# A change to a kernel

A Trainium2 kernel in Tile for eight cores. Each change is traced through the code before it is run; then its result is given, and at the end why.

## The inputs

From the reference program:

~~~python
D_MODEL = 1024
BATCH = 1
SEQ = 256
DEPTH = 2
GRID_W = 64
CTX_LEN = 256
CHUNK = 128
ROWS_PER_CHUNK = CHUNK // GRID_W
A_GROUPS = 4
A_DIM = 128
A_WIDTH = A_GROUPS * A_DIM
B_HEADS = 4
B_DIM = 128
B_WIDTH = B_HEADS * B_DIM
MIX_WIDTH = A_WIDTH + B_WIDTH
REC_HEADS = 8
REC_DK = 128
REC_DV = 128
REC_WIDTH = REC_HEADS * REC_DV
SCAN_CHUNK = 64
D_FF = 2816
N_EXPERTS = 8
TOP_K = 2
D_EXPERT = 3584
EPS = 1e-6
F_FLOOR = 1e-30
kernel_name = 'hybrid_fourier_gmlp_hgrn2_moe_dit'
_drawn_inputs = setup_float32
def setup_float32(seed: int = 0) -> dict:
    key = jax.random.key(0)
    ks = jax.random.split(key, 24)
    n_even = (DEPTH + 1) // 2
    n_odd = DEPTH // 2
    def nrm(k, shape, scale):
        return jax.random.normal(k, shape, jnp.float32) * scale
    def gain(k, shape, noise=0.02):
        return 1.0 + nrm(k, shape, noise)
    return {
        'x': nrm(ks[0], (BATCH, SEQ, D_MODEL), 1.0),
        'c': nrm(ks[1], (BATCH, D_MODEL), 1.0),
        'ctx': nrm(ks[2], (BATCH, CTX_LEN, D_MODEL), 1.0),
        'c_ctx': nrm(ks[3], (D_MODEL,), 1.0),
        'w_ada': nrm(ks[4], (DEPTH, D_MODEL, 6 * D_MODEL), 0.5 * D_MODEL ** -0.5),
        'b_ada': nrm(ks[5], (DEPTH, 6 * D_MODEL), 0.02),
        'norm_mix': gain(ks[6], (DEPTH, D_MODEL)),
        'norm_ffn': gain(ks[7], (DEPTH, D_MODEL)),
        'norm_out': gain(ks[8], (D_MODEL,)),
        'w_in_even': nrm(ks[9], (n_even, D_MODEL, A_WIDTH + 2 * B_WIDTH), D_MODEL ** -0.5),
        'gmlp_w': nrm(ks[10], (n_even, B_HEADS, CHUNK, CHUNK), 0.5 * CHUNK ** -0.5),
        'gmlp_b': gain(ks[11], (n_even, B_HEADS, CHUNK)),
        'w_out_even': nrm(ks[12], (n_even, MIX_WIDTH, D_MODEL), MIX_WIDTH ** -0.5),
        'w_in_odd': nrm(ks[13], (n_odd, D_MODEL, 5 * REC_WIDTH), D_MODEL ** -0.5),
        'rec_lb': gain(ks[14], (n_odd, 2, REC_WIDTH), 0.1),
        'rec_norm': gain(ks[15], (n_odd, REC_WIDTH)),
        'w_out_odd': nrm(ks[16], (n_odd, REC_WIDTH, D_MODEL), REC_WIDTH ** -0.5),
        'ffn_w1': nrm(ks[17], (n_even, D_MODEL, D_FF), D_MODEL ** -0.5),
        'ffn_w3': nrm(ks[18], (n_even, D_MODEL, D_FF), D_MODEL ** -0.5),
        'ffn_w2': nrm(ks[19], (n_even, D_FF, D_MODEL), D_FF ** -0.5),
        'router_w': nrm(ks[20], (n_odd, D_MODEL, N_EXPERTS), D_MODEL ** -0.5),
        'moe_w1': nrm(ks[21], (n_odd, N_EXPERTS, D_MODEL, D_EXPERT), D_MODEL ** -0.5),
        'moe_w3': nrm(ks[22], (n_odd, N_EXPERTS, D_MODEL, D_EXPERT), D_MODEL ** -0.5),
        'moe_w2': nrm(ks[23], (n_odd, N_EXPERTS, D_EXPERT, D_MODEL), D_EXPERT ** -0.5),
    }
def setup_float32(seed=0):
    import zlib
    import numpy as np
    out = dict(_drawn_inputs(seed))
    spreads = {}
    factors = {'ctx': 8.0,
     'c_ctx': 8.0,
     'norm_mix': 6.547,
     'norm_ffn': 10.754,
     'norm_out': 9.193,
     'gmlp_b': 6.526,
     'rec_norm': 25.106}
    for name, (base, spread) in spreads.items():
        noise = np.random.default_rng([zlib.crc32(name.encode()), seed]).standard_normal(out[name].shape)
        drawn = base * np.exp(spread * noise) if base else spread * noise
        out[name] = jnp.asarray(drawn.astype(out[name].dtype))
    for name, factor in factors.items():
        out[name] = (out[name] * factor).astype(out[name].dtype)
    return out
def setup_inputs():
    return {k: jnp.asarray(v).astype(jnp.bfloat16) for k, v in setup_float32(0).items()}
~~~

## The kernel

This version passes the check below. Parts that the changes do not touch are left out, as marked.

~~~python
from contextlib import ExitStack
import numpy as np
import ml_dtypes
import concourse.bass as bass
from concourse import mybir
from concourse.dve_ops import TENSOR_TENSOR_REDUCE
AF = mybir.ActivationFunctionType
ALU = mybir.AluOpType
BF = mybir.dt.bfloat16
F32 = mybir.dt.float32
G8 = [list(range(8))]
EPS = 1e-6
CORES = ("core_a", "core_b", "hbm")
GRP = ("core_b", "hbm")
DBG = None
def input_shard_spec():
    return {
        "w_ada": (None, None, CORES),
        "b_ada": (None, CORES),
        "gmlp_w": (None, GRP, None, None),
        "gmlp_b": (None, GRP, None),
        "rec_norm": (None, CORES),
        "ffn_w1": (None, None, CORES),
        "ffn_w3": (None, None, CORES),
        "ffn_w2": (None, CORES, None),
        "moe_w1": (None, None, None, CORES),
        "moe_w3": (None, None, None, CORES),
        "moe_w2": (None, None, CORES, None),
    }
def _consts():
# ... lines 31 to 40 left out
    for bwd in (False, True):
        seg = np.zeros((8, 128, 128))
        msk = np.zeros((8, 128, 128))
        for li, h in enumerate((64, 32, 16, 8, 4, 2, 1)):
            for blk in range(0, 128, 2 * h):
                m = blk + h
                lo, hi = range(blk, m), range(m, m + h)
                if not bwd:
                    for q in hi:
                        seg[li, m : q + 1, q] = 1
                    for s in lo:
                        seg[li, s + 1 : m, s] = 1
                    msk[li, blk:m, m : m + h] = 1
                else:
                    for q in lo:
                        seg[li, q:m, q] = 1
# ... lines 57 to 87 left out
def kernel(tc, ins, outs):
    nc = tc.nc
    V, S, P, T = nc.vector, nc.scalar, nc.gpsimd, nc.tensor
# ... lines 91 to 95 left out
    LM, WSZ = L0 + 57344, 15360
# ... lines 97 to 99 left out
    ):
        cur = {}
        class Arena:
            def __init__(self, lo, hi):
                self.p, self.hi = lo, hi
            def __call__(self, shape, dt, name):
                n = int(np.prod(shape[1:])) * (2 if dt == BF else 4)
                n = (n + 31) // 32 * 32
                t = sb.tile(list(shape), dt, name=name, offset=self.p)
                self.p += n
                assert self.p <= self.hi, (name, self.p, self.hi)
                return t
        def psf(shape, name):
            t = ps.tile([128, 512], F32, name=name, tag="b")
            n = int(np.prod(shape[1:]))
            v = t[: shape[0], :n]
            if len(shape) == 3:
                v = v.rearrange("p (a b) -> p a b", a=shape[1])
            elif len(shape) == 4:
                v = v.rearrange("p (a b c) -> p a b c", a=shape[1], b=shape[2])
            return v
        def psb(shape, name):
            t = ps.tile([128, 1024], BF, name=name, tag="b")
            n = int(np.prod(shape[1:]))
            v = t[: shape[0], :n]
            if len(shape) == 3:
                v = v.rearrange("p (a b) -> p a b", a=shape[1])
            return v
        junk_ps = ps.tile([128, 512], F32, name="junk_ps", tag="j", bufs=1)
        def warm(n, dep, rhs, bank=None):
            m, w = dep.free_size(), rhs.free_size()
            for _ in range(n):
                T.matmul((bank or junk_ps)[:m, :w], lhsT=dep, rhs=rhs, start=True, stop=True)
        def dbg(name, ap):
            if DBG is not None:
                DBG(nc, name, ap)
        pers = Arena(PERS, L0)
        la = Arena(L0, LM)
        lb = Arena(LM, F0)
        fa = Arena(F0, F0 + 35840)
        RQ = 35840
        fe = Arena(F0 + 35840, 212800)
        fh = Arena(212800 - 16384, 212800)
        fg = Arena(F0 + 35840, 212800)
        def bc(ap, shape):
            return ap.broadcast_to(list(shape))
        SYNC = mybir.DependencyInfo(mybir.DependencyClass.Sync, mybir.DependencyReason.DATA)
        gates = {}
        def load(dst, src, gate=None, eng=None):
            i = (eng or nc.sync).dma_start(out=dst, in_=src)
            if gate is not None:
                tc.add_manual_dep(i.ins, gates[gate].ins.name, SYNC, reason="after the exchange")
            return i
        xs = []
        for nm in ("x", "ctx"):
            xt = la([128, 2, 1024], BF, "in_" + nm)
            load(xt[:], ins[nm][0].rearrange("(a p) c -> p a c", p=128))
            xs.append(xt)
        cv = la([16, 128], BF, "cv")
        load(cv[0:8, :], ins["c"][0].rearrange("(k p) -> k p", p=128), eng=nc.scalar)
        load(cv[8:16, :], ins["c_ctx"][:].rearrange("(k p) -> k p", p=128), eng=nc.scalar)
        misc = pers([128, 5, 128], BF, "misc")
        load(misc[:], c_misc[:, :].rearrange("p (a b) -> p a b", a=5), eng=nc.scalar)
        pid = nc.sync.partition_id()
        grp = pid % 4
        dve_pid = nc.vector.partition_id()
        strm = dve_pid // 4
        sel = la([128, 320], BF, "sel")
        load(sel[:], c_sel[bass.ds(pid, 1)].rearrange("o p c -> (o p) c"))
        vecs = la([128, 128], BF, "vecs")
        V.memset(vecs[:], 0.0)
        load(vecs[32:44, :], ins["b_ada"][:, :].rearrange("l (j p) -> (l j) p", p=128), eng=nc.scalar)
        S.preload_act_table_set("silu_and_others")
        load(vecs[64:80, :], ins["norm_mix"][:, :].rearrange("l (k p) -> (l k) p", p=128), eng=nc.scalar)
        load(vecs[80:96, :], ins["norm_ffn"][:, :].rearrange("l (k p) -> (l k) p", p=128), eng=nc.scalar)
        load(vecs[96:104, :], ins["norm_out"][:].rearrange("(k p) -> k p", p=128), eng=nc.scalar)
        load(vecs[104:105, :], ins["rec_norm"][:, :], eng=nc.scalar)
        ident, ones, prx = misc[:, 0, :], misc[:, 1, :], misc[:, 2, :]
        iota = misc[:, 3:5, :].rearrange("p a b -> p (a b)")
        wada = [la([128, 8, 768], BF, "wada0")]
        def load_ada(l, gate=None):
            for h in range(2):
                load(
                    wada[l][:, h * 4 : h * 4 + 4, :],
                    ins["w_ada"][l].rearrange("(k p) c -> p k c", p=128)[:, h * 4 : h * 4 + 4, :],
                    gate,
                )
        load_ada(0)
        win = la([128, 8, 3, 128], BF, "win")
        def load_win(part, gate=None):
            load(
                win[:, :, part, :],
                ins["w_in_even"][0][:, bass.ds(grp * 128 + part * 512, 128)].rearrange("(k p) c -> p k c", p=128),
                gate,
            )
        load_win(2)
        dft = lb([128, 1280], BF, "dft")
        gw = lb([128, 128], BF, "gw")
        gb = lb([1, 128], BF, "gb")
        load(dft[:], c_dft[:, :])
        load(gw[:], ins["gmlp_w"][0, 0])
        load(gb[:], ins["gmlp_b"][0])
        wout = la([128, 8, 1024], BF, "wout")
        wada.append(la([128, 8, 768], BF, "wada1"))
# ... lines 204 to 206 left out
        wodd = fa([128, 8, 5, 128], BF, "wodd")
        gla = fa([128, 4352], BF, "gla")
        wodd2 = fa([128, 8, 128], BF, "wodd2")
        rw = pers([128, 8, 8], BF, "rw")
        e8 = pers([8, 16], BF, "e8")
        w13 = [sb.tile([128, 8, 960], BF, name=f"w13_{e}", offset=L0 + e * WSZ) for e in range(8)]
        def load_w13(e, gate=None, parts=(0, 1)):
            for i, nm in enumerate(("moe_w1", "moe_w3")):
                if i in parts:
                    load(w13[e][:, :, 512 * i : 512 * i + 448], ins[nm][0, e].rearrange("(k p) c -> p k c", p=128), gate)
        w2 = []
        def load_w2(e, gate=None, parts=(0, 1)):
            if 0 in parts:
                off = W2M + e * 8192 if e < 4 else L0 + (e - 4) * WSZ
                w2.append(sb.tile([128, 4, 1024], BF, name=f"w2_{e}", offset=off))
                P.memset(w2[e][64:128, 3, :], 0.0)
                load(w2[e][:, 0:3, :], ins["moe_w2"][0, e, 0:384].rearrange("(k p) c -> p k c", p=128), gate)
            if 1 in parts:
                load(w2[e][0:64, 3, :], ins["moe_w2"][0, e, 384:448], gate if parts == (1,) else None)
        def loads_moe():
            load_w2(0, "y3", parts=(0,))
        def loads_moe2():
            load_w2(0, "cm", parts=(1,))
            load_w2(1)
            load_w2(2)
            load_w13(5)
            load_w2(3)
        def loads_mixer():
            load_win(1, "snd0")
            load_win(0)
            for h in range(2):
                load(
                    wout[:, h * 4 : h * 4 + 4, :],
                    ins["w_out_even"][0].rearrange("(k p) c -> p k c", p=128)[:, h * 4 : h * 4 + 4, :],
                )
        def loads_ffn():
            load(fw1[:], ins["ffn_w1"][0].rearrange("(k p) c -> p k c", p=128), "a2a1")
            load(fw3[:], ins["ffn_w3"][0].rearrange("(k p) c -> p k c", p=128))
            load(fw2[:, 0:2, :], ins["ffn_w2"][0, 0:256].rearrange("(k p) c -> p k c", p=128))
            load(fw2[0:96, 2, :], ins["ffn_w2"][0, 256:352])
        def loads_odd():
            load_ada(1, "f0")
            for part in (2, 3, 4, 0, 1):
                load(
                    wodd[:, :, part, :],
                    ins["w_in_odd"][0][:, bass.ds(pid * 128 + part * 1024, 128)].rearrange("(k p) c -> p k c", p=128),
                )
            load(gla[:], c_gla[:, :])
            load_w13(0, parts=(0,))
        def loads_wodd2():
            load(
                wodd2[:],
                ins["w_out_odd"][0][:, bass.ds(pid * 128, 128)].rearrange("(k p) c -> p k c", p=128),
                "x2",
            )
            load(rw[:], ins["router_w"][0].rearrange("(k p) e -> p k e", p=128))
            load(e8[:], c_e8[:, :])
            load_w13(0, parts=(1,))
        epst = pers([128, 1], F32, "epst")
        V.memset(epst[:], EPS)
# ... lines 267 to 315 left out
        G = [gs[:, 0:8], gs[:, 8:16]]
        GF = [gs[:, 16:24], gs[:, 24:32]]
# ... lines 318 to 344 left out
        def xn_part(kk):
            ksl = slice(kk * 2, kk * 2 + 2)
            V.tensor_tensor(xn[:, ksl, :], xTb[:, ksl, :], bc(r0[:].unsqueeze(1), (128, 2, 256)), ALU.mult)
        xn_part(0)
# ... lines 349 to 357 left out
        def modvec(l, gain, psh, psc, name):
            A = pers([128, 8, 2], F32, name + "A")
            V.tensor_scalar(A[:], adaT[l][:, psc * 8 : psc * 8 + 8, :], 1.0, None, op0=ALU.add)
            V.tensor_tensor(A[:], A[:], bc(gain.unsqueeze(2), (128, 8, 2)), ALU.mult)
            return A, adaT[l][:, psh * 8 : psh * 8 + 8, :]
        As = pers([128, 8], F32, "As")
        Bs = pers([128, 8], F32, "Bs")
        V.scalar_tensor_tensor(
            As[:].unsqueeze(2), adaT[0][:, 8:16, bass.ds(strm, 1)], 1.0, G[0].unsqueeze(2), op0=ALU.add, op1=ALU.mult
        )
        V.tensor_copy(Bs[:].unsqueeze(2), adaT[0][:, 0:8, bass.ds(strm, 1)])
        hT = fe([128, 8, 256], BF, "hT")
        for k in range(8):
            if k % 3 == 1:
                S.activation(hT[:, k, :], xn[:, k, :], AF.Identity, scale=As[:, k : k + 1], bias=Bs[:, k : k + 1])
            else:
                V.tensor_scalar(hT[:, k, :], xn[:, k, :], As[:, k : k + 1], Bs[:, k : k + 1], op0=ALU.mult, op1=ALU.add)
        dbg("hT", hT[:])
        csd, ct, st = dft[:, 0:256], dft[:, 256:768].rearrange("p (a b) -> p a b", a=2), dft[:, 768:1280].rearrange("p (a b) -> p a b", a=2)
        v_ps = psf([128, 2, 128], "v_ps")
        for tt in range(2):
            for k in range(8):
                T.matmul(v_ps[:, tt, :], lhsT=hT[:, k, tt * 128 : tt * 128 + 128], rhs=win[:, k, 2, :], start=(k == 0), stop=(k == 7))
        v = lb([128, 2, 128], F32, "v")
        S.activation(v[:], v_ps, AF.Gelu)
        u_ps = psf([128, 256], "u_ps")
        for k in range(8):
            T.matmul(u_ps, lhsT=win[:, k, 1, :], rhs=hT[:, k, :], start=(k == 0), stop=(k == 7))
        uT = lb([128, 256], F32, "uT")
        S.activation(uT[:], u_ps, AF.Gelu)
        S.preload_act_table_set("natural_log_exp_and_others")
        gwT_ps = psb([128, 128], "gwT_ps")
        T.transpose(gwT_ps, gw[:], ident)
# ... lines 391 to 405 left out
        for tt in range(2):
            sl = slice(tt * 128, tt * 128 + 128)
            for k in range(8):
                T.matmul(aT_ps[tt], lhsT=win[:, k, 0, :], rhs=hT[:, k, sl], start=(k == 0), stop=(k == 7))
            V.tensor_copy(aT[:, sl], aT_ps[tt])
        for tt in range(2):
# ... lines 412 to 417 left out
        for tt in range(2):
            for w, m_ in ((0, ct), (1, st)):
                T.matmul(ya_ps, lhsT=acs[:, tt, w * 128 : w * 128 + 128], rhs=m_[:, tt, :], start=(n == 0), stop=(n == 3))
                n += 1
        snd1 = lb([128, 8, 2, 32], BF, "snd1")
        S.activation(snd1[:, :, 0, :], ya_ps.rearrange("p (a b) -> p a b", a=8), AF.Copy)
        z_ps = psf([128, 2, 128], "z_ps")
        for tt in range(2):
            T.matmul(z_ps[:, tt, :], lhsT=vn[:, tt, :], rhs=gwT[:], start=True, stop=False)
            T.matmul(z_ps[:, tt, :], lhsT=ones[0:1, :], rhs=gb[:], start=False, stop=True)
        gates["a2a1"] = V.tensor_tensor(
            snd1[:, :, 1, :],
            z_ps.rearrange("p a b -> p (a b)").rearrange("p (a b) -> p a b", a=8),
            uT[:].rearrange("p (a b) -> p a b", a=8),
            ALU.mult,
        )
        dbg("snd1", snd1[:].rearrange("p a b c -> p a (b c)"))
        order_.close()
        def alltoall(dst, src, gate=None):
            with tc.collective(replica_groups=G8, shared_outs=[dst], sems=1) as cc:
                (rv,) = cc.sems
                n = cc.remote_dma_broadcast_einops(dst, src, remote_sem=rv, rearrange="R P S F -> S P R F")
                cc.wait_inc(rv, n, acquire=[dst])
        warm(8, vn[:, 1, :], hot[:])
        rcv1 = lb([128, 2, 4, 2, 32], BF, "rcv1")
        alltoall(rcv1[:].rearrange("p s g a t -> p (s g) (a t)"), snd1[:].rearrange("p r a t -> p r (a t)"), "a2a1")
        loads_ffn()
        def outproj(w, rhs_of, n, name):
            p_ = psf([128, 8, n], name)
            for d in range(8):
                for k in range(8):
                    T.matmul(p_[:, d, :], lhsT=w[:, k, d * 128 : d * 128 + 128], rhs=rhs_of(k), start=(k == 0), stop=(k == 7))
            return p_
        y1 = outproj(wout, lambda k: rcv1[:, :, k % 4, k // 4, :], 64, "y1")
        def gated_add(xin, p_, l, pg, name, cols=2):
            xo = pers([128, 8, 32 * cols], F32, name)
            tmp = lb([128, 8, cols, 32], F32, name + "_t")
            g = adaT[l][:, pg * 8 : pg * 8 + 8, 0:cols]
            V.tensor_tensor(tmp[:], p_.rearrange("p d (s t) -> p d s t", s=cols), bc(g.unsqueeze(3), (128, 8, cols, 32)), ALU.mult)
            V.tensor_tensor(xo[:], tmp[:].rearrange("p d s t -> p d (s t)"), xin, ALU.add)
            return xo
        bc32 = (128, 8, 32)
        def split(ap):
            v_ = ap.rearrange("p d (s t) -> p d s t", s=2)
            return [v_[:, :, s, :] for s in range(2)]
        def norm_split(xv, make, l, gain, psh, psc, name, arena, fill):
            A, B = modvec(l, gain, psh, psc, name)
            sq_ = [arena([128, 8, 32], BF, f"{name}_sq{s}") for s in range(2)]
            xA = [arena([128, 8, 32], F32, f"{name}_xA{s}") for s in range(2)]
            r = [arena([128, 32], F32, f"{name}_r{s}") for s in range(2)]
            hb = [arena([128, 8, 32], BF, f"{name}_hb{s}") for s in range(2)]
            ss = []
            ctx_ = tc.manual_schedule(engines={mybir.EngineType.DVE})
            ctx_.__enter__()
            for s in range(2):
                make(s)
                S.activation(sq_[s][:], xv[s], AF.Square)
                ss.append(psf([128, 32], f"{name}_ss{s}"))
                for k in range(8):
                    T.matmul(ss[s], lhsT=ones, rhs=sq_[s][:, k, :], start=(k == 0), stop=(k == 7))
            for s in range(2):
                S.activation(r[s][:], ss[s], AF.Ln, scale=1.0 / 1024, bias=epst[:])
                S.activation(r[s][:], r[s][:], AF.Exp, scale=-0.5)
                V.tensor_tensor(xA[s][:], xv[s], bc(A[:, :, s : s + 1], bc32), ALU.mult)
            for s in range(2):
                V.tensor_tensor(xA[s][:], xA[s][:], bc(r[s][:].unsqueeze(1), bc32), ALU.mult)
                gates[name] = V.tensor_tensor(hb[s][:], xA[s][:], bc(B[:, :, s : s + 1], bc32), ALU.add)
            ctx_.__exit__(None, None, None)
            warm(fill, sq_[1][:, 0:4, :], hot[:])
            return hb
        x1 = pers([128, 8, 64], F32, "x1")
        x1v, x0v, y1v = split(x1[:]), split(x0[:]), split(y1)
        def make_x1(s):
            V.tensor_tensor(x1v[s], y1v[s], bc(adaT[0][:, 16:24, s : s + 1], bc32), ALU.mult)
            V.tensor_tensor(x1v[s], x1v[s], x0v[s], ALU.add)
        hb1 = norm_split(x1v, make_x1, 0, GF[0], 3, 4, "f0", lb, 16)
        dbg("x1", x1[:])
        def allgather(dst, src, pat="R p a b -> S p R a b", gate=None):
            with tc.collective(replica_groups=G8, shared_outs=[dst], sems=1) as cc:
                (rv,) = cc.sems
                n = cc.remote_dma_broadcast_einops(dst, src, remote_sem=rv, repeat=pat)
                cc.wait_inc(rv, n, acquire=[dst])
        hall = fh([128, 8, 2, 8, 32], BF, "hall")
        with tc.collective(replica_groups=G8, shared_outs=[hall[:]], sems=2) as cc:
            n = [
                cc.remote_dma_broadcast_einops(hall[:, :, s], hb1[s][:], remote_sem=cc.sems[s], repeat="R p a b -> S p a R b")
                for s in range(2)
            ]
            for s in range(2):
                cc.wait_inc(cc.sems[s], n[s], acquire=[hall[:, :, s]])
        loads_odd()
        S.preload_act_table_set("silu_and_others")
        hs = lb([128, 3, 512], BF, "hs")
        sg = lb([128, 512], F32, "sg")
        for ft in range(3):
            m = 128 if ft < 2 else 96
            pa = psf([128, 512], f"pa{ft}")
            pb = psf([128, 512], f"pb{ft}")
            for s in range(2) if ft == 0 else (None,):
                for w, p_ in ((fw1, pa), (fw3, pb)):
                    for k in range(8):
                        o_ = p_[:m] if s is None else p_[:m, s * 256 : s * 256 + 256]
                        r_ = hall[:, k] if s is None else hall[:, k, s]
                        T.matmul(o_, lhsT=w[:, k, ft * 128 : ft * 128 + m], rhs=r_, start=(k == 0), stop=(k == 7))
            S.activation(sg[:m], pa[:m], AF.Silu)
            V.tensor_tensor(hs[:m, ft, :], sg[:m], pb[:m], ALU.mult)
        S.preload_act_table_set("natural_log_exp_and_others")
        fsnd = [lb([128, 8, 4, 2, 32], BF, f"fsnd{h}") for h in range(2)]
        frcv = [fh([128, 8, 4, 64], BF, f"frcv{h}") for h in range(2)]
        for d in range(8):
            p_ = psf([128, 2, 8, 32], f"fy{d}")
            for ft in range(3):
                m = 128 if ft < 2 else 96
                T.matmul(p_, lhsT=fw2[:m, ft, d * 128 : d * 128 + 128], rhs=hs[:m, ft, :], start=(ft == 0), stop=(ft == 2))
            gates["x2"] = V.tensor_tensor(
                fsnd[d // 4][:, :, d % 4, :, :],
                p_.rearrange("p s r t -> p r s t"),
# ... lines 535 to 551 left out
        loads_wodd2()
        y2 = psf([128, 8, 64], "y2")
        for h in range(2):
            for r in range(8):
                T.matmul(y2[:, h * 4 : h * 4 + 4, :], lhsT=ident, rhs=frcv[h][:, r], start=(r == 0), stop=(r == 7))
            if h == 0:
                warm(5, frcv[0][:, 7, 0:2], hot[:])
        tails = Arena(W2O, 212832)
        rn = Arena(L0 + 6 * WSZ, F0)
        hl1 = [tails([128, 8, 8, 32], BF, f"hl1{s}") for s in range(2)]
        x2 = pers([128, 8, 64], F32, "x2")
        x2v, y2v = split(x2[:]), split(y2)
        hb2 = norm_split(
            x2v, lambda s: V.tensor_tensor(x2v[s], y2v[s], x1v[s], ALU.add), 1, G[1], 0, 1, "m1", rn, 12
        )
        dbg("x2", x2[:])
        x2d = pers([128, 8, 32], F32, "x2d")
        x2l = pers([128, 8, 32], F32, "x2l")
        V.tensor_copy(x2l[:], x2v[0])
        with tc.collective(replica_groups=G8, shared_outs=[h[:] for h in hl1] + [x2d[:]], sems=3) as cc:
            n = [
                cc.remote_dma_broadcast_einops(hl1[s][:], hb2[s][:], remote_sem=cc.sems[s], repeat="R p a b -> S p a R b")
                for s in range(2)
            ]
            n.append(cc.remote_dma_broadcast_einops(x2d[:], x2l[:], remote_sem=cc.sems[2], rearrange="R P S F -> S P R F"))
            for s, t in enumerate((*hl1, x2d)):
                cc.wait_inc(cc.sems[s], n[s], acquire=[t[:]])
        load_w13(1, "m1")
        load_w13(2)
        load_w13(3)
        load_w13(4)
# ... lines 583 to 588 left out
        vv = rq([128, 4, 128], BF, "vv")
        kn = rs([128, 4, 256], BF, "kn")
        lhi = rs([128, 4, 256], BF, "lhi")
        llo = rs([128, 4, 256], BF, "llo")
        vvp = psf([128, 4, 128], "vvp")
        FLOOR = float(np.log(1e-30))
# ... lines 595 to 623 left out
        def proj_z(i):
            s = 1 - i
            if i == 0:
                z_ = psf([128, 2, 256], "zz0")
                zz[i] = {0: z_[:, 0:1], 1: z_[:, 1:2], None: z_}
            else:
                zz[i] = {t: psf([128, 1, 256], f"zz1{t}") for t in range(2)}
            for tt in range(2):
                for k in range(8):
                    T.matmul(zz[i][tt][:, 0], lhsT=hl1[s][:, k, tt * 4 : tt * 4 + 4, :], rhs=wodd[:, k, 2:4, :], start=(k == 0), stop=(k == 7))
        def proj_v(i):
            s = 1 - i
            for tt in range(2):
                ti = 2 * i + tt
                for k in range(8):
                    T.matmul(vvp[:, ti, :], lhsT=hl1[s][:, k, tt * 4 : tt * 4 + 4, :], rhs=wodd[:, k, 4, :], start=(k == 0), stop=(k == 7))
        def proj_q(part):
            for k in range(8):
                T.matmul(qg_ps[:, part, :], lhsT=wodd[:, k, part, :], rhs=hl1[0][:, k], start=(k == 0), stop=(k == 7))
        def soft(dst, src):
            S.activation(dst, src, AF.Abs)
            S.activation(dst, dst, AF.Exp, scale=-1.0)
            S.activation(dst, dst, AF.Ln, bias=onet[:])
        def gate(part):
            V.scalar_tensor_tensor(qgf[:, part], qg_ps[:, part], 0.0, qgf[:, part], op0=ALU.min, op1=ALU.subtract)
        def zof(i, h):
            return zz[i][None if h.stop - h.start == 2 else h.start]
        def log_split(i, h):
            sl = slice(2 * i + h.start, 2 * i + h.stop)
            V.scalar_tensor_tensor(lf[i][:, h], zof(i, h), 0.0, az[i][:, h], op0=ALU.min, op1=ALU.subtract)
            V.tensor_scalar(lhi[:, sl], lf[i][:, h], FLOOR, None, op0=ALU.max)
            V.scalar_tensor_tensor(llo[:, sl], lf[i][:, h], FLOOR, lhi[:, sl], op0=ALU.max, op1=ALU.subtract)
        def key_logs(i, h):
            V.tensor_tensor(az[i][:, h], lf[i][:, h], zof(i, h), ALU.subtract)
        def keys(i, h):
            S.activation(kn[:, 2 * i + h.start : 2 * i + h.stop], az[i][:, h], AF.Exp)
        H0, H1, HH = slice(0, 1), slice(1, 2), slice(0, 2)
        proj_q(0)
        soft(qgf[:, 0], qg_ps[:, 0])
        proj_z(1)
        soft(az[1][:, H0], zof(1, H0))
        gate(0)
        S.activation(qgf[:, 0], qgf[:, 0], AF.Exp)
        soft(az[1][:, H1], zof(1, H1))
        log_split(1, H0)
        key_logs(1, H0)
        keys(1, H0)
        proj_v(1)
        V.scalar_tensor_tensor(qb[:], qg_ps[:, 0, :], 128.0 ** -0.5, qgf[:, 0, :], op0=ALU.mult, op1=ALU.mult)
        dbg("lhi", lhi[:])
        dbg("kn", kn[:])
        SEG = [gla[:, 0:1024], gla[:, 1024:2048]]
        MSK = [gla[:, 2048 + 1024 * d : 3072 + 1024 * d].rearrange("p (a b) -> p a b", a=8) for d in range(2)]
        SUF = [gla[:, 4096:4224], gla[:, 4224:4352]]
        Et = [rq2([128, 8, 128], BF, f"E{i}") for i in range(2)]
        Qt = [rq2([128, 8, 128], BF, f"Qp{i}") for i in range(4)]
        Kt = [rq2([128, 7, 128], BF, f"Kp{i}") for i in range(2)]
        Mt = [rq2([128, 8, 128], BF, f"ms{i}") for i in range(4)]
        kT = rq2([128, 2, 2, 128], BF, "kT")
        kt = rq2([128, 2, 4, 128], BF, "kt")
        S0 = rq2([128, 2, 128], F32, "S0")
        S0b = rq2([128, 2, 128], BF, "S0b")
        S1b = rq2([128, 2, 128], BF, "S1b")
        tot = rq2([128, 2], F32, "tot")
        items = ((0, 0), (1, 0), (0, 1), (1, 1))
        slot = {it: i for i, it in enumerate(items)}
        def stage_a(d, tt):
            i = slot[d, tt]
            ti = 2 + tt
            for c in range(2):
                dp = psf([128, 4, 128], f"dp{i}{c}")
                for a, src in enumerate((lhi, llo)):
                    T.matmul(
                        dp, lhsT=src[:, ti, d * 128 : d * 128 + 128], rhs=SEG[d][:, c * 512 : c * 512 + 512], start=(a == 0), stop=(a == 1)
                    )
                S.activation(Et[i % 2][:, c * 4 : c * 4 + 4, :], dp, AF.Exp)
        def stage_q(d, tt):
            i = slot[d, tt]
            qs = qb[:, tt * 128 : tt * 128 + 128]
            V.tensor_tensor(Qt[i][:], Et[i % 2][:], bc(qs.unsqueeze(1), (128, 8, 128)), ALU.mult)
        def stage_k(d, tt, eng):
            i = slot[d, tt]
            eng.tensor_tensor(Kt[i % 2][:], Et[i % 2][:, 0:7, :], bc(kT[:, d, tt, :].unsqueeze(1), (128, 7, 128)), ALU.mult)
        sps = {}
        def stage_s(d, tt):
            i = slot[d, tt]
            qs = qb[:, tt * 128 : tt * 128 + 128]
            K_, Q_ = Kt[i % 2], Qt[i]
            for c in range(2):
                sps[i, c] = psf([128, 4, 128], f"sp{i}{c}")
                for l_ in range(4 * c, 4 * c + 4):
                    lk, rq_ = (K_[:, l_, :], Q_[:, l_, :]) if l_ < 7 else (kT[:, d, tt, :], qs)
                    T.matmul(sps[i, c][:, l_ % 4, :], lhsT=lk, rhs=rq_, start=True, stop=True)
        def stage_m(d, tt):
            i = slot[d, tt]
            for c in range(2):
                V.tensor_tensor(Mt[i][:, 4 * c : 4 * c + 4, :], sps[i, c], MSK[d][:, 4 * c : 4 * c + 4, :], ALU.mult)
# ... lines 721 to 742 left out
        def decayed_keys():
            for d in range(2):
                V.tensor_tensor(kt[:, d, 0:2], kt[:, d, 0:2], kn[:, 0:2, d * 128 : d * 128 + 128], ALU.mult)
                V.tensor_tensor(kt[:, d, 2 + d], kt[:, d, 2 + d], kn[:, 2 + d, d * 128 : d * 128 + 128], ALU.mult)
        def states():
            st_ps = psf([128, 2, 2, 128], "st_ps")
            for d in range(2):
                for i in range(2):
                    T.matmul(st_ps[:, d, 0, :], lhsT=kt[:, d, i, :], rhs=vv[:, i, :], start=(i == 0), stop=(i == 1))
                T.matmul(st_ps[:, d, 1, :], lhsT=kt[:, d, 2 + d, :], rhs=vv[:, 2 + d, :], start=True, stop=True)
            S.activation(S0[:], st_ps[:, :, 0, :], AF.Copy)
            S.activation(S0b[:], S0[:], AF.Copy)
            return st_ps
        def key_T(tt):
            kT_ps = psb([128, 2, 128], f"kT_ps{tt}")
            for d in range(2):
                T.transpose(kT_ps[:, d, :], kn[:, 2 + tt, d * 128 : d * 128 + 128], ident)
            V.tensor_copy(kT[:, :, tt, :], kT_ps)
# ... lines 761 to 794 left out
        snd3 = rq2([128, 8, 32], BF, "snd3")
# ... lines 796 to 798 left out
        def stage_o(tt, d):
            if d is not None:
                for l_ in range(8):
                    T.matmul(
                        o_ps[tt], lhsT=vv[:, 2 + tt, :], rhs=Mt[slot[d, tt]][:, l_, :], start=(d == 0 and l_ == 0), stop=False, skip_group_check=True
                    )
                return
            for d in range(2):
                first = (tt == 0) == (d == 0)
                T.matmul(
                    o_ps[tt], lhsT=(S0b if first else S1b)[:, d, :], rhs=Qt[slot[d, tt]][:, 7, :], start=False, stop=(d == 1), skip_group_check=True
                )
        stage_o(0, 0)
# ... lines 812 to 821 left out
        def stage_n(tt):
            sl = slice(tt * 128, tt * 128 + 128)
            S.activation(osq[:, tt, :], o_ps[tt], AF.Square)
            so = psf([128, 128], f"so{tt}")
            T.matmul(so, lhsT=ones, rhs=osq[:, tt, :], start=True, stop=True)
            S.activation(ro[:, tt, :], so, AF.Ln, scale=1.0 / 128, bias=epst[:])
            S.activation(ro[:, tt, :], ro[:, tt, :], AF.Exp, scale=-0.5)
            V.tensor_tensor(ro[:, tt, :], ro[:, tt, :], gf[:, sl], ALU.mult)
            gates["y3"] = V.tensor_tensor(snd3[:].rearrange("p a b -> p (a b)")[:, sl], o_ps[tt], ro[:, tt, :], ALU.mult)
        stage_o(0, None)
        stage_n(0)
        stage_o(1, 1)
        stage_o(1, None)
        stage_n(1)
        order_.close()
        dbg("snd3", snd3[:])
        rcv3 = fa([128, 8, 256], BF, "rcv3")
        mbk = [ps.tile([128, 512], F32, name=f"mbk{i}", tag="b") for i in range(7)] + [junk_ps]
        for i in range(6):
            S.activation(mbk[i][:], hot[:], AF.Copy, scale=0.0)
        small_i = [0]
        def psm(shape):
            small_i[0] ^= 1
            t = mbk[6 + small_i[0]]
            v = t[: shape[0], : int(np.prod(shape[1:]))]
            if len(shape) == 3:
                v = v.rearrange("p (a b) -> p a b", a=shape[1])
            return v
        tc_ = tc.manual_schedule(engines={mybir.EngineType.DVE, mybir.EngineType.PE})
        tc_.__enter__()
        cc_ = tc.collective(replica_groups=G8, shared_outs=[rcv3[:]], sems=1)
        cc = cc_.__enter__()
        n = cc.remote_dma_broadcast_einops(
            rcv3[:], snd3[:].rearrange("p a b -> p (a b)"), remote_sem=cc.sems[0], repeat="R p a -> S p R a"
        )
        gates["y3"] = cc.last_trigger
# ... lines 858 to 864 left out
        mo.p = MO
        warm(3, snd3[:, 4:8, :], hot[:])
        y3 = psm([128, 256])
        for k in range(8):
# ... lines 869 to 950 left out
        def weights():
            V.tensor_scalar(p1[:], e2[:], 1.0, None, op0=ALU.add)
            V.reciprocal(p1[:], p1[:])
            V.tensor_tensor(p2[:], p1[:], e2[:], ALU.mult)
            V.tensor_tensor(eq[0][:], eq[0][:], bc(p1[:].unsqueeze(2), (128, 2, 8)), ALU.mult)
            V.tensor_tensor(eq[1][:], eq[1][:], bc(p2[:].unsqueeze(2), (128, 2, 8)), ALU.mult)
            V.tensor_tensor(cn[:], eq[0][:], eq[1][:], ALU.add)
# ... lines 958 to 962 left out
        hse = [mo([128, 4, 256], BF, f"hse{i}") for i in range(2)]
# ... lines 964 to 966 left out
        def onehot(e, eng):
            for tt in range(2):
                eng.tensor_scalar(oh[e % 3][:, tt, :], iota, rk1[:, tt, e : e + 1], None, op0=ALU.is_equal)
# ... lines 970 to 979 left out
        shV = [V.shape_register(e) for e in range(8)]
# ... lines 981 to 986 left out
        def offsets():
            nTb = pers([8, 128], BF, "nTb")
            V.tensor_copy(nTb[:], nT_ps)
            no_ps = mbk[5][:, 0:8]
            T.matmul(no_ps, lhsT=nTb[:], rhs=e8[:, 8:16], start=True, stop=True)
            V.tensor_copy(noff[:, 0:8], no_ps[0:1, :])
            V.tensor_scalar(noff[:, 8:9], no_ps[0:1, 7:8], -256.0, 0.0, op0=ALU.add, op1=ALU.max)
            V.tensor_copy(offs[:], no_ps)
        def dyn(ap, e):
            return ap.shape_from_register(shp[e])
        xe = [mo([128, 8, 256], BF, f"xe{i}") for i in range(2)]
        sgt = [mo([128, 256], F32, f"sgt{i}") for i in range(2)]
        for t in sgt:
            P.memset(t[:], 0.0)
        assert mo.p <= MO + 27648
        def gather(e, kk):
            gp = mbk[(6 + kk % 2) if e else (3, 4, 1, 2)[kk]][:].rearrange("p (a b) -> p a b", a=2)
            for h in range(2):
                for tt in range(2):
                    T.matmul(
                        dyn(gp[:, h, :], e),
                        lhsT=hn[:, tt, kk * 2 + h, :],
                        rhs=dyn(oh[e % 3][:, tt, :], e),
                        start=(tt == 0),
                        stop=(tt == 1),
                    )
            dst = xe[e % 2][:, kk * 2 : kk * 2 + 2, :]
            for h in range(2):
                if kk == 3 or (e == 0 and kk == 1):
                    S.activation(
                        dst[:, h, :].shape_from_register(shS[e]),
                        gp[:, h, :].shape_from_register(shS[e]),
                        AF.Identity,
                        bias=B3[:, kk * 2 + h, 0:1],
                    )
                    continue
                V.tensor_scalar(
                    dst[:, h, :].shape_from_register(shV[e]),
                    gp[:, h, :].shape_from_register(shV[e]),
                    B3[:, kk * 2 + h, 0:1],
                    None,
                    op0=ALU.add,
                )
        def pack(e):
            P.tensor_copy(w13[e][:, :, 448:512], w13[e][:, :, 896:960])
        def up(e, ft):
            f0 = ft * 128
            bank = mbk[(e * 4 + ft) % 3]
            ab = bank[:].rearrange("p (a b) -> p a b", a=2)
            for i in range(2 if ft < 3 else 1):
                for k in range(8):
                    c0 = f0 + 512 * i if ft < 3 else 384
                    w_ = w13[e][:, k, c0 : c0 + 128]
                    T.matmul(dyn(ab[:, i, :], e), lhsT=w_, rhs=dyn(xe[e % 2][:, k, :], e), start=(k == 0), stop=(k == 7))
            m = 128 if ft < 3 else 64
            o_, b_ = sgt[ft % 2], ab[:, 1, :] if ft < 3 else ab[64:128, 0, :]
            S.activation(o_[:].shape_from_register(shS[e]), ab[:, 0, :].shape_from_register(shS[e]), AF.Silu)
            V.custom_op(
                TENSOR_TENSOR_REDUCE,
                out=hse[e % 2][:m, ft, :].shape_from_register(shV[e]),
                in0=o_[:m].shape_from_register(shV[e]),
                in1=b_.shape_from_register(shV[e]),
                s1=1.0,
            )
        def down(e, dd):
            yp = mbk[3 + (e * 4 + dd) % 3][:].rearrange("p (a b) -> p a b", a=2)
            for h in range(2):
                d = dd * 2 + h
                for ft in range(4):
                    T.matmul(
                        dyn(yp[:, h, :], e),
                        lhsT=w2[e][:, ft, d * 128 : d * 128 + 128],
                        rhs=dyn(hse[e % 2][:, ft, :], e),
                        start=(ft == 0),
                        stop=(ft == 3),
                    )
            def dst(regs):
                if e == 7:
                    return yc[:, 2 * dd : 2 * dd + 2, 256:768][:, :, bass.ds(regs[8], 256)]
                return yc[:, 2 * dd : 2 * dd + 2, bass.ds(regs[e], 256)]
            if dd == 3 or (e == 7 and dd == 1):
                V.tensor_copy(dst(oregV), yp)
            else:
                S.activation(dst(oregS), yp, AF.Copy)
        ow = [mo([128, 512], BF, f"ow{i}") for i in range(2)]
# ... lines 1072 to 1088 left out
        def slot_rows(tt):
            for c in range(2):
                for hh in range(2):
                    P.tensor_scalar(
                        ow[c][:, hh * 256 : hh * 256 + 256],
                        iota,
                        (qm if hh == 0 else qm2)[:, tt, c : c + 1],
                        qm[:, tt, 2 + c : 3 + c],
                        op0=ALU.is_equal,
                        op1=ALU.mult,
                    )
            P.tensor_tensor(ow[0][:], ow[0][:], ow[1][:], ALU.add)
        def slot_cols(tt):
            op_ = psm([128, 4, 128])
            for st_ in range(4):
                T.matmul(op_[:, st_, :], lhsT=ow[0][:, st_ * 128 : st_ * 128 + 128], rhs=ident, start=True, stop=True)
            S.activation(pw[:, :, tt * 128 : tt * 128 + 128], op_, AF.Copy)
# ... lines 1106 to 1111 left out
        gather(0, 2)
        gather(0, 3)
        offsets()
        order_.close()
        oreg = []
        for en in (mybir.EngineType.DVE, mybir.EngineType.Activation):
            _, r_ = nc.values_load_multi_w_load_instructions(
                noff[0:1, 0:8], engines=[en], min_val=0, max_val=512, skip_runtime_bounds_check_because=why
            )
            _, r7 = nc.values_load_multi_w_load_instructions(
                noff[0:1, 8:9], engines=[en], min_val=0, max_val=256, skip_runtime_bounds_check_because=why
            )
            oreg.append(list(r_) + list(r7))
        oregV, oregS = oreg
        def step(e):
            if e < 7:
                pack(e + 1)
            if e + 2 < 8:
                onehot(e + 2, P)
            for j in range(4):
                if e < 8:
                    up(e, j)
                if e > 0:
                    down(e - 1, j)
                if e < 7:
                    for kk in ((0,), (1,), (2, 3), ())[j]:
                        gather(e + 1, kk)
            if e == 1:
                weights()
                slots_of()
            if e in (2, 5):
                slot_rows(e // 5)
            if e == 4:
                slot_cols(0)
            if e == 0:
                load_w13(6)
                load_w2(4)
                load_w13(7)
            elif e < 4:
                load_w2(4 + e)
        yr = [sb.tile([128, 8, 256], BF, name=f"yr{h}", offset=L0 + 4 * WSZ + h * 4096) for h in range(2)]
        lb = Arena(L0 + 5 * WSZ, MO)
        yn = lb([128, 4, 128], BF, "yn")
        with tc.manual_schedule(engines={mybir.EngineType.DVE, mybir.EngineType.PE}):
# ... lines 1156 to 1172 left out
            for h in range(2):
                ypair = [mbk[h + 3 * i][:, 0:128] for i in range(2)]
                for i in range(2):
# ... lines 1176 to 1178 left out
                        )
                    if i:
                        V.tensor_copy(yn[:, 2 * h + i, :], ypair[i])
                    else:
                        S.activation(yn[:, 2 * h + i, :], ypair[i], AF.Copy)
                if h == 0:
                    for st_ in range(2):
                        T.matmul(mt, lhsT=yn[:, st_, :], rhs=pw[:, st_, :], start=(st_ == 0), stop=False)
            S.preload_act_table_set("natural_log_exp_and_others")
            for st_ in range(2, 4):
                T.matmul(mt, lhsT=yn[:, st_, :], rhs=pw[:, st_, :], start=False, stop=(st_ == 3))
        order_ = ExitStack()
        order_.enter_context(tc.manual_schedule(engines={mybir.EngineType.DVE, mybir.EngineType.PE}))
        x4 = lb([128, 256], F32, "x4")
        V.scalar_tensor_tensor(x4[:], mt, gfr[:], x3[:], op0=ALU.mult, op1=ALU.add)
        dbg("x4", x4[:])
        xgs = lb([128, 256], BF, "xgs")
        V.tensor_scalar(xgs[:], x4[:], gor[:], None, op0=ALU.mult)
        sq4 = lb([128, 256], BF, "sq4")
        S.activation(sq4[:], x4[:], AF.Square)
        xg = lb([128, 8, 256], BF, "xg")
        sss = lb([128, 2], F32, "sss")
        ssg = lb([128, 8, 2], F32, "ssg")
        s4_ps = psm([128, 2])
        for tt in range(2):
            T.matmul(s4_ps[:, tt : tt + 1], lhsT=sq4[:, tt * 128 : tt * 128 + 128], rhs=ones[:, 0:1], start=True, stop=True)
        V.tensor_copy(sss[:], s4_ps)
        with tc.collective(replica_groups=G8, shared_outs=[xg[:], ssg[:]], sems=2) as cc:
            n0 = cc.remote_dma_broadcast_einops(xg[:], xgs[:], remote_sem=cc.sems[0], repeat="R p a -> S p R a")
            n1 = cc.remote_dma_broadcast_einops(ssg[:], sss[:], remote_sem=cc.sems[1], repeat="R p a -> S p R a")
            cc.wait_inc(cc.sems[0], n0, acquire=[xg[:]])
# ... lines 1210 to 1216 left out
        for tt in range(2):
            for h in range(2):
                p_ = mbk[tt * 2 + h]
                for k in range(4):
                    T.matmul(p_[:, k * 128 : k * 128 + 128], lhsT=xg[:, h * 4 + k, tt * 128 : tt * 128 + 128], rhs=ident, start=True, stop=True)
                sl = slice(h * 512, h * 512 + 512)
                if h:
                    V.tensor_scalar(og[:, tt, sl], p_[:], sst[:, tt : tt + 1], None, op0=ALU.mult)
                else:
                    S.activation(og[:, tt, sl], p_[:], AF.Copy, scale=sst[:, tt : tt + 1])
                if tt:
                    (nc.sync if h else nc.scalar).dma_start(out=outs[0][0][tt * 128 : tt * 128 + 128, sl], in_=og[:, tt, sl])
            if tt == 0:
                nc.sync.dma_start(out=outs[0][0][0:128, :], in_=og[:, 0, :])
        order_.close()
~~~

## The check

Each version is built for the chip and then run in the instruction-level simulator with its race detector on. The run must end, and the outputs must be finite and agree with the reference within bounds. A version can fail by a data race, a semaphore race, a deadlock, NaN or inf, wrong values, a read of memory that it has not written, or a refusal by the build. The simulator fills memory that was never written with NaN and refuses most reads of bytes that still belong to an earlier tile. Tile gives a tile its slot at its first write; tiles of one tag take their slots in the order in which the code first writes them, while other ready work may be reordered; a deadlock over slots is found when the kernel is built. The race detector takes semaphore waits and drains, with what follows from them, as order. Queue order serves between TensorE's matmuls and transposes, except in the row-tile case below; on another engine it does not order a compute instruction's write after an earlier compute instruction's read, whatever the distance. It also counts as data races, when nothing orders them, two engines on one PSUM bank and 32-partition quadrant, reads included; two matmuls from different row tiles of one tiling mode into one bank and quadrant; and two Pool instructions in which different Q7 cores both read or both write the same 16 partitions, the cores being counted from each operand's start partition. A wait on an engine's compute instruction covers its earlier compute instructions. Most reads of SBUF or PSUM bytes last written under another tensor's name are refused, padding included.

## Change 1, to the kernel above

~~~diff
--- before.py
+++ after.py
@@ -1033,13 +1033,17 @@
             f0 = ft * 128
             bank = mbk[(e * 4 + ft) % 3]
             ab = bank[:].rearrange("p (a b) -> p a b", a=2)
-            for i in range(2 if ft < 3 else 1):
+            two = ft < 3 or e == 7
+            for i in range(2 if two else 1):
                 for k in range(8):
                     c0 = f0 + 512 * i if ft < 3 else 384
                     w_ = w13[e][:, k, c0 : c0 + 128]
-                    T.matmul(dyn(ab[:, i, :], e), lhsT=w_, rhs=dyn(xe[e % 2][:, k, :], e), start=(k == 0), stop=(k == 7))
+                    r_ = 128
+                    if two and ft == 3:
+                        r_, w_ = 64, w13[e][:, k, 384 + 512 * i : 448 + 512 * i]
+                    T.matmul(dyn(ab[:r_, i, :], e), lhsT=w_, rhs=dyn(xe[e % 2][:, k, :], e), start=(k == 0), stop=(k == 7))
             m = 128 if ft < 3 else 64
-            o_, b_ = sgt[ft % 2], ab[:, 1, :] if ft < 3 else ab[64:128, 0, :]
+            o_, b_ = sgt[ft % 2], ab[:m, 1, :] if two else ab[64:128, 0, :]
             S.activation(o_[:].shape_from_register(shS[e]), ab[:, 0, :].shape_from_register(shS[e]), AF.Silu)
             V.custom_op(
                 TENSOR_TENSOR_REDUCE,
@@ -1124,7 +1128,7 @@
             oreg.append(list(r_) + list(r7))
         oregV, oregS = oreg
         def step(e):
-            if e < 7:
+            if e < 6:
                 pack(e + 1)
             if e + 2 < 8:
                 onehot(e + 2, P)
~~~

### Trace

1. The hunks.
 - In `up`, `two = ft < 3 or e == 7` makes i run 0 and 1 at ft = 3 for e = 7. This touches bank `mbk[(7*4+3) % 3]` = `mbk[1]`.
 - For that case `r_, w_ = 64, w13[e][:, k, 384 + 512 * i : 448 + 512 * i]`, and the output becomes `ab[:64, i, :]`.
 - `b_` becomes `ab[:m, 1, :]` where `two` holds.
 - In `step`, `if e < 6` drops `pack(7)`. No semaphore, tag or tile size changes.

2. Cases meant to stay the same. For ft 0 to 2, r_ = 128 and m = 128, so `ab[:128, i, :]` and `ab[:128, 1, :]` are the old operands. For e = 0..6 at ft = 3, `two` is false: one group with c0 = 384, columns 384:512, and `b_` = `ab[64:128, 0, :]`. Those need columns 448:512 from `pack`. Steps 0..5 call pack(1)..pack(6). The call for expert 0 is not among the printed lines, and the diff does not touch it.

3. Are the new weight columns right? `load_w13` puts `moe_w1` at 0:448 and `moe_w3` at 512:960. For i = 0 the slice is 384:448, the last 64 of w1. For i = 1 it is 896:960, the last 64 of w3 and exactly the source of the removed copy. Both are 64 wide within 960, so the products are the old ones, w3's at other partitions.

4. Does anything still read `w13[7][:, :, 448:512]`, which now nobody writes under that name? Expert 7 reads 0:128, 128:256 and 256:384, then 512:640, 640:768 and 768:896, then 384:448 and 896:960. The gap is skipped. Printed later code reads no `w13`. Those bytes may hold an older tile's data, but no read reaches them.

5. Is the 64-wide matmul legal, and does it accumulate correctly? The contraction still starts at partition 0 and covers 128 rows, so there is one row tile. The output starts at PSUM partition 0, a permitted column position. By the Trainium skill's PSUM page, a first matmul clears the written bits over the whole bank on the quadrants written, here 0 and 1. The i = 0 group finishes k = 7 before i = 1 issues `start=True`; the clearing removes bits, not data. i = 0 fills columns 0:256 and i = 1 fills 256:512, so each sum survives as at ft < 3.

6. What does the activation now read? `S.activation(o_[:]..., ab[:, 0, :]..., AF.Silu)` still covers 128 partitions, while ft = 3 of expert 7 writes only 0..63. Are partitions 64..127 unwritten, or another tile's? Bank indices in step 7 are 28 % 3 = 1, 29 % 3 = 2, 30 % 3 = 0 and 31 % 3 = 1. So `up(7, 0)` wrote `mbk[1]` on all 128 partitions, through `dyn(..., e)` with the same expert's register, hence over the same columns. `mbk[1]` was also zero-filled by `S.activation(mbk[i][:], hot[:], AF.Copy, scale=0.0)` and is the same tile throughout. `down(6, j)` uses banks 3 to 5 and step 7 gathers nothing. The upper half is therefore finite gate values of ft = 0. Silu of them lands in `sgt[1][64:128]`, and the product takes `o_[:64]`. The stale half is read legally and then ignored.

7. Vector operands: `hse[1][:64, 3, :]`, `sgt[1][:64]` and `ab[:64, 1, :]` have equal partition counts and start at 0. Only one tensor comes from PSUM, as the Trainium skill's PSUM page requires. The output rows are the old ones, so `down(7)` meets the same `hse` and zeroed `w2[7][64:128, 3, :]`. `shV[e]` already served 64-partition operands; with `shp[e]` a 64-partition matmul output is new, and its construction is left out. Its uses vary only the free dimension, so nothing printed ties it to 128 partitions.

8. Races on `mbk[1]`. The ACT read names `ab[:, 0, :]` and the Vector read waits on `sgt[1]`, so they follow each other. Both i groups precede the ACT read in the code; Tile serializes two engines' accesses to one bank, so ACT waits for i = 1 also. The next `up` writers are none; the tail's `ypair` (`mbk[h + 3 * i]`, h = 1) writes `mbk[1]` later, and Tile tracks it against both reads.

9. Removing `pack(7)`: which waits went with it? TensorE's dependency on Pool for columns 448:512, no longer needed. The w3 matmuls depend on the load of 512:960 directly. Any later tile over these addresses would still wait on the matmul reads. No `gates` entry came from `pack`, and Pool only loses an instruction.

10. Weighing: no fault stands. The riskiest access is the 128-partition Silu read in step 6; it is closed by `bank = mbk[(e * 4 + ft) % 3]`, which gives ft = 0 and ft = 3 of expert 7 one bank, and by the zero fill. The remaining doubt is the unseen shape register on 64 output partitions. The forecast is that the version passes.

Verdict before the run: it passes the check (chance of passing: 90 in 100).

### Result

The version was refused by the build.

~~~text
AssertionError: this matmul with shape_from_register operands is refused. Verified on hardware, with 128 partitions in rhs and in out at tile_position (0, 0): bf16 without a perf_mode; fp8 DoubleRow / DoubleRowSwInterleave without is_transpose. Got perf_mode=None, rhs dtype bfloat16, 128 partitions in rhs and 64 in out at (0, 0), is_transpose=false on TRN2
~~~

## Trying a fix

The message refuses a matmul with shape-register operands whose `rhs` has 128 partitions and whose `out` has 64 at (0, 0); the verified form has 128 in both. Of the printed matmuls that use `dyn`, only `up(7, 3)` has 64: `r_, w_ = 64, ...` makes the output `dyn(ab[:r_, i, :], e)`, for i = 0 and for i = 1. Step 7 left this open. A repair has to supply 128 stationary columns without reading the gap 448:512, which nobody packs now. Columns 320:448 and 832:960 are loaded whole, and their last 64 are the wanted w1 and w3 columns. Both products then land in partitions 64..127, so the Vector operands must start there. A copy would bring `pack(7)` back, and a matmul without the register would read columns of `xe` beyond the count.

~~~diff
--- before.py
+++ after.py
@@ -1037,17 +1037,15 @@
             for i in range(2 if two else 1):
                 for k in range(8):
-                    c0 = f0 + 512 * i if ft < 3 else 384
+                    c0 = (f0 if ft < 3 else 320) + 512 * i if two else 384
                     w_ = w13[e][:, k, c0 : c0 + 128]
-                    r_ = 128
-                    if two and ft == 3:
-                        r_, w_ = 64, w13[e][:, k, 384 + 512 * i : 448 + 512 * i]
-                    T.matmul(dyn(ab[:r_, i, :], e), lhsT=w_, rhs=dyn(xe[e % 2][:, k, :], e), start=(k == 0), stop=(k == 7))
+                    T.matmul(dyn(ab[:, i, :], e), lhsT=w_, rhs=dyn(xe[e % 2][:, k, :], e), start=(k == 0), stop=(k == 7))
             m = 128 if ft < 3 else 64
-            o_, b_ = sgt[ft % 2], ab[:m, 1, :] if two else ab[64:128, 0, :]
+            p0 = 64 if two and ft == 3 else 0
+            o_, b_ = sgt[ft % 2], ab[p0 : p0 + m, 1, :] if two else ab[64:128, 0, :]
             S.activation(o_[:].shape_from_register(shS[e]), ab[:, 0, :].shape_from_register(shS[e]), AF.Silu)
             V.custom_op(
                 TENSOR_TENSOR_REDUCE,
                 out=hse[e % 2][:m, ft, :].shape_from_register(shV[e]),
-                in0=o_[:m].shape_from_register(shV[e]),
+                in0=o_[p0 : p0 + m].shape_from_register(shV[e]),
                 in1=b_.shape_from_register(shV[e]),
                 s1=1.0,
~~~

Every matmul of `up` again writes 128 partitions, the form the message names as verified, and those of expert 7 read only loaded columns: 832 + 128 ends at 960. Silu now reads fresh values on all partitions. The new risk is the product: `in0` and `in1` start at partition 64 and the output at 0. Experts 0 to 6 already use that shift for `in1`, and only one input lies in SBUF. A refusal of the shifted `in0` is unlikely, so a pass is expected. Chance of passing: 88 in 100.

The patched version passed the check.

The run confirms the 128-partition form for these matmuls and the product with both inputs starting at partition 64 and its output at 0; the patched version was not run on a chip. The patch cures the fault for the check. `pack(7)` stays dropped and no order is added. Given up is only the placement in partitions 0 to 63: rows 0 to 63 now repeat earlier columns. No other printed `dyn` matmul needs mending.

## Why change 1 failed

The rule that decides is the builder's: a bf16 matmul with shape-register operands is accepted only in the form verified on hardware, with all partitions in use on both sides. It comes from the message. Before the change `pack` kept the 64-wide tail inside it, by placing w3's last columns behind w1's so that one stationary block of 128 columns served both.

On a chip. The build refuses this version, so no program exists and nothing reaches a chip.

The trace in hindsight. Step 7 went wrong. It saw that with `shp[e]` "a 64-partition matmul output is new", then closed it with "Its uses vary only the free dimension, so nothing printed ties it to 128 partitions", which rests on the absence of a rule. Step 5 tested `ab[:64, i, :]` as an ordinary matmul (row tile, column position, written bits) and assumed that this covers a register-shaped one.

The printed code gave the hint. Every printed `dyn` output in `gather`, `up` and `down` of the passing kernel covers 128 partitions, and zeroing `w2[e][64:128, 3, :]` lets `down` keep 128 partitions in rhs too. The 64-partition operands with `shV[e]` are Vector operands and say nothing about TensorE. Step 10 named the doubt and still ranked the Silu read as riskiest; its "no fault stands" and its forecast of a pass are false for the reason given at step 7. The arithmetic of steps 3 and 6 stands on a recount.

To carry over. When a change narrows the partitions of rhs or of out in a matmul whose operands use `shape_from_register`, check it against the builder's verified form for such operands: 128 partitions in rhs and out at (0, 0). A form that is legal for an ordinary matmul, or already used by Vector operands, does not show it.
